# A change to a kernel

A Trainium2 kernel in raw Bass. Each change is traced through the code before it is run; then its result is given, and at the end why.

## The inputs

From the reference program:

~~~python
D_MODEL = 1024
BATCH = 1
SEQ = 256
DEPTH = 2
N_META = 16
RWKV_HEAD_DIM = 64
RWKV_WIDTH = D_MODEL // 4
RWKV_HEADS = RWKV_WIDTH // RWKV_HEAD_DIM
DECAY_LORA = 32
AAA_LORA = 32
GATE_LORA = 64
DIFF_QK_DIM = 64
DIFF_V_DIM = 2 * DIFF_QK_DIM
DIFF_WIDTH = D_MODEL // 2
DIFF_HEADS = DIFF_WIDTH // DIFF_V_DIM
CONV_WIDTH = D_MODEL - RWKV_WIDTH - DIFF_WIDTH
CONV_K = 3
ROPE_THETA = 500000.0
ROPE_DIM = DIFF_QK_DIM // 4
Q_BLOCK = 128
D_FF = 2816
N_EXPERTS = 8
TOP_K = 2
MOE_BLOCK = 256
N_DENSE = (DEPTH + 1) // 2
N_MOE = DEPTH // 2
NORM_EPS = 1e-6
RWKV_GN_EPS = 64e-5
SUBLN_EPS = 1e-5
NEG_INF = -1e30
RWKV_COLS = 3 * RWKV_WIDTH + DECAY_LORA + AAA_LORA + GATE_LORA
DIFF_COLS = 2 * DIFF_HEADS * 2 * DIFF_QK_DIM + DIFF_HEADS * DIFF_V_DIM
CONV_COLS = 3 * CONV_WIDTH
IN_COLS = RWKV_COLS + DIFF_COLS + CONV_COLS
kernel_name = "hymba_rwkv7_diffattn_shortconv_moe"
~~~

The reference program's inputs, by name, type and shape:

~~~text
x: float32 [1, 256, 1024]
meta_tokens: float32 [16, 1024]
mix_norm_g: float32 [2, 1024]
w_in: float32 [2, 1024, 3200]
tm_mu: float32 [2, 896]
tm_w0: float32 [2, 256]
tm_w_decay_up: float32 [2, 32, 256]
tm_a0: float32 [2, 256]
tm_w_a_up: float32 [2, 32, 256]
tm_w_g_up: float32 [2, 64, 256]
tm_k_k: float32 [2, 256]
tm_k_a: float32 [2, 256]
tm_r_k: float32 [2, 4, 64]
tm_gn_g: float32 [2, 256]
tm_gn_b: float32 [2, 256]
da_q_norm_g: float32 [2, 64]
da_k_norm_g: float32 [2, 64]
da_lambda_q1: float32 [2, 64]
da_lambda_k1: float32 [2, 64]
da_lambda_q2: float32 [2, 64]
da_lambda_k2: float32 [2, 64]
da_subln_g: float32 [2, 128]
sc_conv_w: float32 [2, 3, 256]
w_out: float32 [2, 1024, 1024]
ffn_norm_g: float32 [2, 1024]
ffn_w_gate: float32 [1, 1024, 2816]
ffn_w_up: float32 [1, 1024, 2816]
ffn_w_down: float32 [1, 2816, 1024]
router_w: float32 [1, 1024, 8]
moe_w_gate: float32 [1, 8, 1024, 2816]
moe_w_up: float32 [1, 8, 1024, 2816]
moe_w_down: float32 [1, 8, 2816, 1024]
~~~

## The kernel

This version passes the check below. Parts that the changes do not touch are left out, as marked.

~~~python
import math
from collections import namedtuple
from contextlib import ExitStack
import numpy as np
import concourse.bass as bass
from concourse import mybir
F32 = mybir.dt.float32
F32R = mybir.dt.float32r
I32 = mybir.dt.int32
U32 = mybir.dt.uint32
ALU = mybir.AluOpType
ACT = mybir.ActivationFunctionType
AXX = mybir.AxisListType.X
P = 128
D = 1024
DC = D // P
SEQ = 256
META = 16
T = SEQ + META
TILES = [(0, 128), (128, 128), (256, 16)]
OUT_TILES = [(META, 128), (META + 128, 128)]
NT = len(OUT_TILES)
# ... lines 23 to 26 left out
FF = 2816
FC = FF // P
NE = 8
TOPK = 2
IN_COLS = 3200
# ... lines 32 to 38 left out
CAP = 96
MAXO = (SEQ * TOPK) // CAP
NIT = NE + MAXO + 1
NFLAG = NE * (-(-SEQ // CAP) - 1)
SMALL_RING = 5
BIG_RING = 6
PARTS = 3
IN_PARTS = 2
SLOT = 2048
PIECE = 2 * P
# ... lines 49 to 55 left out
CONSTS = ["ident", "ones", "blk", "rope", "m16t", "m16", "moff", "m32s", "m32i", "causal", "tri"]
# ... lines 57 to 88 left out
def build(nc, A, out):
    ctx = ExitStack()
    with ctx:
        def sb(name, shape, dt=F32):
            return ctx.enter_context(nc.sbuf_tensor(name, shape, dt))
        def sems(*names):
            return namedtuple("Semaphores", names)(*(ctx.enter_context(nc.semaphore(n)) for n in names))
        ps = ctx.enter_context(nc.psum_tensor("ps", [P, 8, 512], F32))
        hT = sb("hT", [P, DC, T])
# ... lines 98 to 102 left out
        wide = CAP * -(-SEQ // CAP)
        cst = sb("cst", [P, P * len(CONSTS) + 3 * T + wide])
        C = namedtuple("Tables", CONSTS)(*(cst[:, P * k:P * k + P] for k in range(len(CONSTS))))
        o = P * len(CONSTS)
        cosT, sinT, resetT = (cst[:, o + k * T:o + (k + 1) * T] for k in range(3))
        iotaT = cst[:, o + 3 * T:o + 3 * T + wide]
        epsT = sb("epsT", [P, 3])
        msT = sb("msT", [P, 4 * T])
        rsT = sb("rsT", [P, 4 * T])
        small = sb("small", [P, 64])
# ... lines 113 to 133 left out
        sqT = carve(DC, T)
        used[0] = o_at = -(-used[0] // 8) * 8
        oT = carve(DC, T)
# ... lines 137 to 182 left out
        xm_hi, xm_lo = carve_parts("xm_hi", DC, CAP), carve_parts("xm_lo", DC, CAP)
# ... lines 184 to 189 left out
        oneh = carve(NT, CAP)
        gsel = carve(NT, 1)
        gslot = carve(1)
        lgS, sel, posx, gates, oh1, oh2, top8 = (carve(NT, NE) for _ in range(7))
# ... lines 194 to 197 left out
        tab = sb("tab", [1, 2, NIT], I32)
# ... lines 199 to 221 left out
        MIXN, FFNN = -(-IN_COLS // PIECE) + D // PIECE, 3 * FF // PIECE
        STATIC = 2 * MIXN + FFNN
        slot_of, prior, filled = [], [], [0] * BIG_RING
        last = [None] * BIG_RING
        load_value = []
# ... lines 227 to 239 left out
        per_item = [len(range(s, FFNN, BIG_RING)) for s in range(BIG_RING)]
        assert FFNN % PARTS == 0
        loaded = [ctx.enter_context(nc.semaphore(f"piece_in_slot{s}")) for s in range(BIG_RING)]
        S = sems(
            "consts_in", "params_act", "params_pool", "x_in", "lora_w_in", "out_stored", "router_in",
            "eps_set", "pads_zero", "vcol_mm", "vcol_ready", "vhalf_ready", "dve_chain", "pool_chain",
            "x_mm", "h_ready", "sq_ready", "nsum_mm", "root_ready", "kk_max", "rs_ready", "hn_ready",
            "proj_mm", "proj_act", "proj_dve",
            "shift_d", "hx_ready", "lora_act", "lora_sig", "lora_mm", "lora_out",
# ... lines 249 to 266 left out
        def freed(k):
            if MIXN <= k < MIXN + FFNN:
                return S.lo_ready, k - MIXN + 1
            l, q = (0, k) if k < MIXN else (1, k - MIXN - FFNN)
            n_in = -(-IN_COLS // PIECE)
# ... lines 272 to 287 left out
        def together(one, other):
            going = [one, other]
            while going:
                going = [g for g in going if next(g, "end") != "end"]
        LVM, LVA, LVD = (11, 8), (6, 5), (5, 3)
        HALVES = 6
        NORMS = 5
        tall = [(MIXG, A["mix_norm_g"].rearrange("l (c p) -> (l c) p", p=P)),
                (MU, A["tm_mu"].rearrange("l (c p) -> (l c) p", p=P)),
                (W0, A["tm_w0"].rearrange("l (c p) -> (l c) p", p=P)),
                (A0, A["tm_a0"].rearrange("l (c p) -> (l c) p", p=P)),
                (KK, A["tm_k_k"].rearrange("l (c p) -> (l c) p", p=P)),
                (KA, A["tm_k_a"].rearrange("l (c p) -> (l c) p", p=P)),
                (RK, A["tm_r_k"].rearrange("l (c a) n -> (l c) (a n)", a=2)),
# ... lines 302 to 310 left out
        def _(sp):
# ... lines 312 to 319 left out
            for stage in (mixer_loads(0),
                          ffn_loads(A["ffn_w_gate"][0], A["ffn_w_up"][0], A["ffn_w_down"][0]),
                          mixer_loads(1)):
                for src, width in stage:
# ... lines 324 to 326 left out
                    if MIXN <= k < MIXN + FFNN and SMALL_RING <= s:
                        sp.wait_ge(S.h_ready, 2 * DC)
                    dst = slot(s)[:, 0:width].rearrange("p (c n) -> p c n", c=src.shape[1])
                    sp.dma_start(dst, src).then_inc(loaded[s], 16)
                    k += 1
            def item_loads(i, expert, first, end):
                pieces = list(ffn_loads(*(A[n][0, expert] for n in ("moe_w_gate", "moe_w_up", "moe_w_down"))))
                for j in range(first, end):
                    src = pieces[j][0]
                    if j != 2 * FFNN // 3:
                        after = item_prior[j + 1 if j + 1 == 2 * FFNN // 3 else j]
                        sp.wait_ge(S.lo_ready, i * FFNN + (FFNN + after + 1))
                    dst = slot(j % BIG_RING).rearrange("p (c n) -> p c n", c=src.shape[1])
                    sp.dma_start(dst, src).then_inc(loaded[j % BIG_RING], 16)
            sp.wait_ge(S.wout_mm, 2 * DC)
            item_loads(0, 0, 0, PARTS)
            with sp.Fori(0, NE - 1) as i:
                item_loads(i, i, PARTS, SMALL_RING)
                sp.wait_ge(S.h_ready, 4 * DC)
                item_loads(i, i, SMALL_RING, FFNN)
                item_loads(i + 1, i + 1, 0, PARTS)
            sp.wait_ge(S.table_ready, 1)
# ... lines 349 to 360 left out
        def _(pool):
# ... lines 362 to 370 left out
            for first, half, src in halves:
                row = DEPTH * first
                pool.dma_start(vrow[row:row + DEPTH, 64 * half:64 * half + 64], src).then_inc(S.params_pool, 16)
            for k, eps in enumerate((NORM_EPS, GN_EPS, SUB_EPS)):
                pool.memset(epsT[:, k:k + 1], eps).then_inc(S.eps_set, 1)
            for l in range(DEPTH):
                pool.wait_ge(S.h_ready, DC * (2 * l + 1))
# ... lines 378 to 381 left out
                pool.tensor_tensor(sqT[:, 0:7, :], prev(RWKV_CH, 1, 7), cur(RWKV_CH, 7),
                                   ALU.subtract).then_inc(S.shift_d, 1)
# ... lines 384 to 395 left out
                pool.tensor_tensor(oT[:, 6:8, :], oT[:, 6:8, :], cur(BG_CH, 2), ALU.mult).then_inc(S.oc_ready, 1)
                qk_cosine(l, 1)
        @block.scalar
        def _(act):
            for first, src in tall:
                row = DEPTH * first
# ... lines 402 to 405 left out
            def lambdas():
                act.wait_ge(S.lam_mm, 2)
                act.activation(small[:, 2:4], ps[:, 3, 0:2], ACT.Exp).then_inc(S.lam_exp, 1)
                act.activation(small[:, 4:6], ps[:, 4, 0:2], ACT.Exp).then_inc(S.lam_exp, 1)
            def squares(idx):
                for k in range(2):
                    act.wait_ge(S.h_ready, DC * idx + 4 * (k + 1))
                    act.activation(sqT[:, 4 * k:4 * k + 4, :], hT[:, 4 * k:4 * k + 4, :],
                                   ACT.Square).then_inc(S.sq_ready, 1)
            def inverse_root(dst, tmp, src, scale, eps, logged, done, k):
                bias = {} if eps is None else {"bias": epsT[:, eps:eps + 1]}
                act.activation(tmp, src, ACT.Ln, scale=scale, **bias).then_inc(logged, 1)
                act.wait_ge(logged, k)
                act.activation(dst, tmp, ACT.Exp, scale=-0.5).then_inc(done, 1)
            def chunked(x, n):
                return x[:, 0:n * T].rearrange("p (c t) -> p c t", c=n)
            def norm_root(idx):
                act.wait_ge(S.nsum_mm, idx + 1)
                inverse_root(rsT[:, 0:T], msT[:, 0:T], ps[:, 7, 0:T], 1.0 / D, 0, S.root_ready, S.rs_ready,
                             NORMS * (idx // 2) + (1 if idx % 2 == 0 else NORMS))
            def in_high(l, q):
                k, n = (MIXN + FFNN) * l + q, min(PIECE, IN_COLS - PIECE * q)
                act.wait_ge(loaded[slot_of[k]], 16 * load_value[k])
                if q >= IN_PARTS:
                    act.wait_ge(S.proj_mm, NCH * l + 2 * (q - IN_PARTS) + 2)
                act.activation(wp_hi[:, q % IN_PARTS, 0:DC * n], slot(slot_of[k])[:, 0:DC * n],
# ... lines 432 to 509 left out
            def attention(l):
                def squares_gains(k):
                    act.activation(sqT[:, 4 * k:4 * k + 4, :], cur(Q_CH + 4 * k, 4), ACT.Square).then_inc(S.qk_sq, 1)
# ... lines 513 to 534 left out
                for u in range(14):
# ... lines 536 to 547 left out
                    if u >= 4 and u % 3 == 1:
                        h = u // 3 - 1
                        act.wait_ge(S.ob_mm, 4 * l + h + 1)
                        inverse_root(rsT[:, h * T:h * T + T], msT[:, h * T:h * T + T], ps[:, 3, 0:T], 1.0 / P, 2,
                                     S.ob_root, S.ob_inv, 4 * l + h + 1)
                    yield
            def output(l, h):
# ... lines 555 to 557 left out
                act.activation(sqT[:, h, :], oat[:, h, :], ACT.Square).then_inc(S.osq_ready, 1)
            def high(g, slot_no, value, parts):
                act.wait_ge(loaded[slot_no], value)
                if parts is not None:
                    act.wait_ge(S.parts_used, parts)
                act.activation(w_hi[:, g % PARTS, :], slot(slot_no), ACT.Copy).then_inc(S.hi_ready, 1)
# ... lines 564 to 569 stand in the diff
                    act.wait_ge(S.h_ready, DC * (2 * l + 1))
                squares(2 * l)
                in_high(l, 0)
                norm_root(2 * l)
# ... lines 574 to 584 left out
                for n in range(0, NCH, 2):
# ... lines 586 to 593 left out
                    if n == 16:
# ... lines 595 to 597 left out
                        inverse_root(rsT[:, 0:2 * T], msT[:, 0:2 * T], msT[:, 0:2 * T], 1.0, None, S.root_ready,
                                     S.rs_ready, NORMS * l + 2)
                together(rwkv(l), attention(l))
                squares(2 * l + 1)
                if l == 0:
# ... lines 603 to 609 left out
                    for j in range(FFNN):
# ... lines 611 to 617 left out
                        if j + PARTS < FFNN:
                            dense_high(j + PARTS)
                        if j % 2 and s < FC // 2:
                            act.wait_ge(S.hid_prod, s + 1)
                            act.activation(hd_hi[:, 2 * s:2 * s + 2, :], hmd[:, s % 2],
# ... lines 623 to 632 stand in the diff
                n = OUT_TILES[i][1]
                act.activation(hnTok[0:n, i, 0:512], ps[0:n, 2, :], ACT.Copy).then_inc(S.hntok_ready, 1)
                act.wait_ge(S.hntok_mm, k + 2)
# ... lines 636 to 642 stand in the diff
                    act.wait_ge(S.gather_mm, 2 * i + (half + 1))
                    act.activation(xm_hi[:, 4 * half:4 * half + 4, :],
                                   ps[:, 4 + half, 0:4 * CAP].rearrange("p (c t) -> p c t", c=4),
                                   ACT.Copy).then_inc(S.xm_hi_ready, 1)
            def slots_turned(i):
                act.wait_ge(S.oht_mm, i + 1)
                act.activation(ohT[0:CAP, :], ps[0:CAP, 6, 0:SEQ], ACT.Copy).then_inc(S.oht_ready, 1)
            gathered_high(0)
            slots_turned(0)
            act.wait_ge(S.table_ready, 1)
            n_items = act.value_load(ntab[0:1, 0:1], min_val=NE, max_val=NE + MAXO)
            act.preload_act_table(ACT.Silu)
            with act.Fori(0, n_items) as i:
                for j in range(FFNN):
                    s = j // 2
                    if j + PARTS < FFNN:
                        item_high(i, j + PARTS)
                    elif j < FFNN - 1:
                        item_high(i + 1, j + PARTS - FFNN)
                    if j % 2 and s < FC // 2:
                        act.wait_ge(S.parts_used, i * FFNN + (FFNN + j + 1))
# ... lines 664 to 672 left out
                act.wait_ge(S.parts_used, i * FFNN + 2 * FFNN)
                for z in range(2):
                    act.activation(y_hi[0:CAP, 512 * z:512 * z + 512], ps[0:CAP, 6 + z, :], ACT.Copy,
                                   scale=gslot[0:CAP, :]).then_inc(S.y_hi_ready, 1)
# ... lines 677 to 684 left out
        def _(dve):
# ... lines 686 to 692 left out
            def norm(idx, g):
                l = idx // 2
                dve.wait_ge(S.rs_ready, NORMS * l + (1 if idx % 2 == 0 else NORMS))
# ... lines 696 to 698 left out
            def in_low(l, q):
                k, n = (MIXN + FFNN) * l + q, min(PIECE, IN_COLS - PIECE * q)
                dve.wait_ge(S.wp_hi_ready, (NCH // 2 + 1) * l + q + 1)
                dve.tensor_tensor(wp_lo[:, q % IN_PARTS, 0:DC * n], slot(slot_of[k])[:, 0:DC * n],
                                  wp_hi[:, q % IN_PARTS, 0:DC * n], ALU.subtract).then_inc(S.wp_lo_ready, 1)
            def hx(l, c):
                dve.scalar_tensor_tensor(out=hxT[:, c, :], in0=sqT[:, c, :], scalar=vc(l, MU + c),
                                         in1=cur(c)[:, 0, :], op0=ALU.mult, op1=ALU.add).then_inc(S.hx_ready, 1)
            R, K, V = hxT[:, 0:2, :], hxT[:, 2:4, :], hxT[:, 4:6, :]
            def prep(l, n):
# ... lines 709 to 711 left out
                if n == 7:
# ... lines 713 to 715 left out
                    dve.tensor_scalar(lora[64:128, :], lora[64:128, :], 0.5, 0.5, ALU.mult,
                                      ALU.add).then_inc(S.lora_sig, 1)
# ... lines 718 to 744 left out
                if n == 17:
# ... lines 746 to 749 left out
                    dve.wait_ge(S.rs_ready, NORMS * l + 2)
# ... lines 751 to 776 left out
            def matrices(l, i):
# ... lines 778 to 780 left out
                def half(k):
# ... lines 782 to 793 left out
                dve.tensor_tensor(qm[0:n, :, 0:n], mt16[0:n, :, 0:n], bc(C.ident[0:n, 0:n], 4),
                                  ALU.add).then_inc(S.q1_ready, 1)
# ... lines 796 to 798 left out
                def add_to_q(need, have):
# ... lines 800 to 802 left out
                    dve.tensor_tensor(qm[0:n, :, 0:n], quad(6, n), qm[0:n, :, 0:n], ALU.add).then_inc(S.lvl_dve, 1)
# ... lines 804 to 833 left out
            def chain(l):
                dve.wait_ge(S.wt_act, 6 * l + 6)
                for c in range(NCHUNK):
# ... lines 837 to 854 left out
                    else:
                        step(dve.tensor_tensor(pst, stT[:, c], tail(PtT[:, :, CH * c + CH - 1], NR), ALU.mult))
                        dve.wait_ge(S.st_mm, 8 * l + c + 1)
                        dve.tensor_tensor(stT[:, c + 1], new, pst, ALU.add).then_inc(S.st_ready, 1)
                    dve.wait_ge(S.st_ready, 8 * l + c + 1)
                    yield
            def group_norm(l):
                dve.wait_ge(S.gn_mm, 2 * l + 1)
                dve.scalar_tensor_tensor(out=eT, in0=ps[:, 4:6, 0:T], scalar=-1.0 / NR, in1=eT, op0=ALU.mult,
                                         op1=ALU.add).then_inc(S.gn_cent, 1)
# ... lines 865 to 871 left out
                dve.tensor_tensor(oT[:, 0:2, :], eT, gT, ALU.mult).then_inc(S.oa_ready, 1)
                yield
            def qk_norm_rope(l, k):
# ... lines 875 to 882 left out
                dve.wait_ge(S.rs_ready, NORMS * l + 3 + k)
# ... lines 884 to 892 left out
            def softmax(l):
                def normalised(h):
                    at = slice(h * T, h * T + T)
                    dve.wait_ge(S.ob_inv, 4 * l + h + 1)
                    dve.scalar_tensor_tensor(out=oT[:, 2 + h, :], in0=oat[:, h, :], scalar=small[:, 8 + l:9 + l],
                                             in1=rsT[:, at], op0=ALU.mult, op1=ALU.mult).then_inc(S.ob_ready, 1)
# ... lines 899 to 906 left out
                def difference(u):
# ... lines 908 to 916 left out
                    dve.scalar_tensor_tensor(out=pd[0:n, b, 0:m], in0=prob[0:n, b, 0, 0:m], scalar=stat[0:n, b, 2:3],
                                             in1=scaled[0:n, 0:m], op0=ALU.mult,
                                             op1=ALU.subtract).then_inc(S.pd_ready, 1)
# ... lines 920 to 944 left out
            def low(g, slot_no):
                dve.tensor_tensor(w_lo[:, g % PARTS, :], slot(slot_no), w_hi[:, g % PARTS, :],
                                  ALU.subtract).then_inc(S.lo_ready, 1)
# ... lines 948 to 950 left out
            def item_low(i, j):
                dve.wait_ge(S.hi_ready, i * FFNN + (FFNN + j + 1))
                low(j, j % BIG_RING)
            for c in range(DC):
                dve.wait_ge(S.x_mm, c + 1)
                dve.tensor_copy(hT[:, c, :], ps[:, c % 2, 0:T]).then_inc(S.h_ready, 1)
# ... lines 957 to 960 left out
            for l in range(DEPTH):
# ... lines 962 to 964 left out
                dve.tensor_tensor(small[:, l:l + 1], vc(l, LAMQ), vc(l, LAMK), ALU.mult).then_inc(S.lam_prod, 1)
            def lambdas():
                dve.wait_ge(S.lam_exp, 2)
                step(dve.tensor_tensor(small[:, 6:8], small[:, 2:4], small[:, 4:6], ALU.subtract))
                for l in range(DEPTH):
                    step(dve.tensor_scalar(small[:, 6 + l:7 + l], small[:, 6 + l:7 + l], LAM_INIT[l], None, ALU.add))
            for l in range(DEPTH):
# ... lines 972 to 974 left out
                for c in range(DC):
                    dve.wait_ge(S.xp_hi_ready, DC * l + c + 1)
                    dve.tensor_tensor(xp_lo[:, c, :], hnT[:, c, :], xp_hi[:, c, :],
                                      ALU.subtract).then_inc(S.xp_lo_ready, 1)
# ... lines 979 to 983 left out
                    dve.tensor_copy(projT[:, n, 2:T + 2], ps[:, 1, 0:T]).then_inc(S.proj_dve, 1)
                    if n // 2 + IN_PARTS <= NCH // 2:
                        in_low(l, n // 2 + IN_PARTS)
                    prep(l, n)
# ... lines 988 to 994 stand in the diff
                if l == 0:
                    for c in range(DC):
                        dve.wait_ge(S.xd_hi_ready, c + 1)
                        dve.tensor_tensor(xd_lo[:, c, :], hnT[:, c, :], xd_hi[:, c, :],
                                          ALU.subtract).then_inc(S.xd_lo_ready, 1)
                    dense_low(1)
                    dense_low(2)
                    for j in range(FFNN):
# ... lines 1003 to 1008 left out
                        if j + PARTS < FFNN:
                            dense_low(j + PARTS)
                        if j % 2 and s < FC // 2:
                            dve.wait_ge(S.hd_hi_ready, s + 1)
                            dve.tensor_tensor(hd_lo[:, 2 * s:2 * s + 2, :], hmd[:, s % 2], hd_hi[:, 2 * s:2 * s + 2, :],
                                              ALU.subtract).then_inc(S.hd_lo_ready, 1)
                    for c in range(DC):
                        if c < DC - 1:
                            dve.wait_ge(S.down_mm, c + 1)
# ... lines 1018 to 1023 stand in the diff
                step(dve.max(top8[:, i, :], lgS[:, i, :]))
                step(dve.max_index(idx8[:, i, :], top8[:, i, :], lgS[:, i, :]))
            dve.tensor_tensor(gw[:, :, 1], top8[:, :, 1], top8[:, :, 0], ALU.subtract).then_inc(S.gap_ready, 1)
            step(dve.tensor_copy(fidx, idx8[:, :, 0:2]))
            for j, oh in ((0, oh1), (1, oh2)):
                step(dve.tensor_tensor(oh, bc(iotaT[:, 0:NE], NT), tail(fidx[:, :, j], NE), ALU.is_equal))
            dve.tensor_tensor(sel, oh1, oh2, ALU.add).then_inc(S.sel_ready, 1)
            dve.wait_ge(S.gap_exp, 1)
            step(dve.tensor_scalar(gw[:, :, 0], gw[:, :, 1], 1.0, None, ALU.add))
            step(dve.reciprocal(gw[:, :, 0], gw[:, :, 0]))
            step(dve.tensor_tensor(gw[:, :, 1], gw[:, :, 1], gw[:, :, 0], ALU.mult))
            for j, oh in ((0, oh1), (1, oh2)):
                step(dve.tensor_tensor(oh, oh, tail(gw[:, :, j], NE), ALU.mult))
            step(dve.tensor_tensor(gates, oh1, oh2, ALU.add))
            dve.wait_ge(S.pos_mm, 1)
# ... lines 1039 to 1045 stand in the diff
                step(dve.tensor_copy(ev[0:1, NE * r:NE * r + NE], iotaT[0:1, 0:NE]))
                step(dve.memset(ov[0:1, NE * r:NE * r + NE], float(CAP * (r + 1))))
            step(dve.tensor_tensor_scan(incl[0:1, :], C.ones[0:1, 0:NFLAG], flag[0:1, :], 0.0, ALU.mult, ALU.add))
            step(dve.memset(fsum[:], 0.0))
            step(dve.tensor_scalar(fsum[0:1, 1, NIT - 1:NIT], incl[0:1, NFLAG - 1:NFLAG], float(NE), None, ALU.add))
# ... lines 1051 to 1053 left out
            step(dve.tensor_tensor(eqg[0:1], bc(incl[0:1, :], MAXO), tail(iotaT[0:1, 1:1 + MAXO], NFLAG), ALU.is_equal))
            step(dve.tensor_copy(fsum[0:1, 0, 0:NE], iotaT[0:1, 0:NE]))
            for row, values in ((0, ev), (1, ov)):
                step(dve.tensor_tensor(pick[0:1], eqg[0:1], bc(values[0:1, :], MAXO), ALU.mult))
# ... lines 1058 to 1086 stand in the diff
                    s = j // 2
                    if j + PARTS < FFNN:
                        item_low(i, j + PARTS)
                    elif j + PARTS == FFNN:
                        item_low(i + 1, 0)
                    if j == FC + 2:
                        one_hot(i + 1)
                    if j % 2 and s < FC // 2:
                        dve.wait_ge(S.msilu_ready, i * (FC // 2) + (s + 1))
                        dve.tensor_tensor(hmTok[0:CAP, s % 2, :], ps[0:CAP, 2 + s % 2, 0:PIECE], sgm[0:CAP, s % 2, :],
                                          ALU.mult).then_inc(S.mhid_prod, 1)
                    if j % 2 and 1 <= s <= FC // 2:
                        dve.wait_ge(S.hm_hi_ready, i * (FC // 2) + s)
                        dve.tensor_tensor(hm_lo[:, 2 * s - 2:2 * s, :],
                                          ps[:, 4 + (s - 1) % 2, 0:2 * CAP].rearrange("p (c t) -> p c t", c=2),
                                          hm_hi[:, 2 * s - 2:2 * s, :], ALU.subtract).then_inc(S.hm_lo_ready, 1)
                for z in range(2):
                    dve.wait_ge(S.y_hi_ready, 2 * i + (z + 1))
                    dve.scalar_tensor_tensor(out=y_lo[0:CAP, 512 * z:512 * z + 512], in0=ps[0:CAP, 6 + z, :],
                                             scalar=gslot[0:CAP, :], in1=y_hi[0:CAP, 512 * z:512 * z + 512],
                                             op0=ALU.mult, op1=ALU.subtract).then_inc(S.y_lo_ready, 1)
                item_low(i + 1, 1)
                gathered_low(i + 1)
                for c in range(DC):
                    dve.wait_ge(S.scat_mm, DC * i + (c + 1))
                    dve.tensor_tensor(hT[:, c, META:T], ps[:, c % 4, 0:SEQ], hT[:, c, META:T],
                                      ALU.add).then_inc(S.h_item, 1)
                slot_gates(i + 1)
                item_low(i + 1, 2)
            for i, (t0, n) in enumerate(OUT_TILES):
# ... lines 1117 to 1119 left out
        def _(pe):
            mm = pe.matmul
            def group(out, pairs, start=True, stop=True, **kw):
                pairs = list(pairs)
                for k, (a, b) in enumerate(pairs):
                    ins = mm(out, a, b, start=start and k == 0, stop=stop and k == len(pairs) - 1, **kw)
                return ins
            def piece_view(k, n):
                return slot(slot_of[k])[:, 0:DC * n].rearrange("p (c n) -> p c n", c=DC)
            def norm_sum(idx):
                for c in range(DC):
                    if c % 4 == 0:
                        pe.wait_ge(S.sq_ready, 2 * idx + c // 4 + 1)
                    ins = mm(ps[:, 7, 0:T], C.ones, sqT[:, c, :], start=c == 0, stop=c == DC - 1)
                ins.then_inc(S.nsum_mm, 1)
            def project(l, n):
                q = n // 2
                width = min(PIECE, IN_COLS - PIECE * q)
                w = [x[:, q % IN_PARTS, 0:DC * width].rearrange("p (c n) -> p c n", c=DC) for x in (wp_hi, wp_lo)]
                if n % 2 == 0:
                    pe.wait_ge(S.wp_lo_ready, (NCH // 2 + 1) * l + q + 1)
# ... lines 1141 to 1150 left out
            def rwkv_lora(l):
# ... lines 1152 to 1154 left out
                for k, (a, b) in enumerate(((0, 32), (32, 64), (64, 128))):
                    for p in range(2):
                        ins = mm(ps[:, 2 + 2 * k + p, 0:T], lora_w[a:b, P * p:P * p + P], lora[a:b, :],
# ... lines 1158 to 1178 left out
            def matrices(l, i):
# ... lines 1180 to 1192 left out
                def half(k):
# ... lines 1194 to 1264 left out
            def chain(l):
                pe.wait_ge(S.wt_act, 6 * l + 6)
                for c in range(NCHUNK):
# ... lines 1268 to 1278 left out
                    for h in range(4):
                        p, q = h // 2, 64 * (h % 2)
                        mm(ps[q:q + 64, 6, 64 * p:64 * p + 64], tokBK[r:r + n, i, 1, 64 * h:64 * h + 64],
                           tokAV[r:r + n, i, 1, 64 * h:64 * h + 64], start=p == 0, stop=False, skip_group_check=True)
                    pe.wait_ge(S.u_ready, NCHUNK * l + c + 1)
                    for h in range(4):
                        p, q = h // 2, 64 * (h % 2)
                        ins = mm(ps[q:q + 64, 6, 64 * p:64 * p + 64], tokBK[r:r + n, i, 0, 64 * h:64 * h + 64],
                                 uTok[r:r + n, i, 64 * h:64 * h + 64], start=False, stop=True, skip_group_check=True)
                    ins.then_inc(S.st_mm, 1)
                    yield
            def outputs(l):
                pe.wait_ge(S.u_ready, NCHUNK * (l + 1))
                for h in range(4):
                    p, q = h // 2, 64 * (h % 2)
                    for i, (t0, n) in enumerate(TILES):
                        mm(ps[q:q + 64, 4 + h, t0:t0 + n], tokAV[0:n, i, 1, 64 * h:64 * h + 64], rkm[i][0:n, h, 0:n],
                           start=i == 0, stop=False, skip_group_check=True)
                        mm(ps[q:q + 64, 4 + h, t0:t0 + n], uTok[0:n, i, 64 * h:64 * h + 64], rbm[i][0:n, h, 0:n],
                           start=False, stop=False, skip_group_check=True)
                    for c in range(1, NCHUNK):
                        t0, n = CH * c, min(CH, T - CH * c)
                        ins = mm(ps[q:q + 64, 4 + h, t0:t0 + n], stT[q:q + 64, c, p, :], RtT[q:q + 64, p, t0:t0 + n],
                                 start=False, stop=True, skip_group_check=True)
# ... lines 1303 to 1314 stand in the diff
                yield
                for i in range(3):
                    yield from matrices(l, i)
                yield from chain(l)
                yield from outputs(l)
            def attention(l):
                yield
                for i, (t0, n) in enumerate(TILES):
                    for h in range(4):
                        ins = pe.transpose(ps[0:n, i, P * h:P * h + P], cur(V_CH + h)[:, 0, t0:t0 + n], C.ident)
                    ins.then_inc(S.vt_mm, 1)
                yield
                for k in range(2):
# ... lines 1328 to 1332 left out
                    head_sums(0, sqT[:, 4 * k:4 * k + 4, :], S.qk_mm)
                    yield
                    pe.wait_ge(S.qg_ready, 8 * l + 4 * k + 4)
                    pe.wait_ge(S.root_ready, NORMS * l + 3 + k)
# ... lines 1337 to 1354 left out
                def turn(u):
# ... lines 1356 to 1360 left out
                    for k in range(i + 1):
                        k0, kn = TILES[k]
                        ins = pe.transpose(ps[0:kn, 2, P * k:P * k + n], pd[0:n, u % 2, k0:k0 + kn], C.ident[0:n, 0:n])
                    ins.then_inc(S.pt_mm, 1)
                def values(h):
# ... lines 1366 to 1368 left out
                    for k, (k0, kn) in enumerate(TILES):
                        ins = mm(ps[:, 3, k0:T], vTok[0:kn, k, P * h:P * h + P], pT[0:kn, k, k0:T],
                                 start=k == 0, stop=k == 2, skip_group_check=True)
                    ins.then_inc(S.o_mm, 1)
                pe.wait_ge(S.qk_ready, 2 * l + 2)
                for u in range(14):
# ... lines 1375 to 1379 left out
                    if 1 <= u < 13:
                        turn(u - 1)
                    if u >= 4 and u % 3 == 1:
                        h = u // 3 - 1
# ... lines 1384 to 1402 stand in the diff
                for k, (a, b) in enumerate(pairs):
                    ins = mm(out, lhs[a], rhs[b], start=first and k == 0, stop=last and k == 2)
                return ins
            def weights(j, width):
                return [w[:, j % PARTS, :].rearrange("p (c n) -> p c n", n=width) for w in (w_hi, w_lo)]
            pe.wait_ge(S.consts_in, 16)
            pe.wait_ge(S.x_in, 64)
            for c in range(DC):
                if c >= 2:
                    pe.wait_ge(S.h_ready, c - 1)
                for i, (t0, n) in enumerate(TILES):
                    ins = pe.transpose(ps[:, c % 2, t0:t0 + n], xTok[0:n, i, P * c:P * c + P], C.ident[0:n, 0:n])
# ... lines 1415 to 1419 left out
            pe.transpose(ps[:, 2, 0:nr], vrow[0:nr, :], C.ident[0:nr, 0:nr]).then_inc(S.vcol_mm, 1)
            pe.wait_ge(S.lam_prod, DEPTH)
            mm(ps[:, 3, 0:DEPTH], C.ones[0:64, :], small[0:64, 0:DEPTH], start=True, stop=True).then_inc(S.lam_mm, 1)
            mm(ps[:, 4, 0:DEPTH], C.ones[64:P, :], small[64:P, 0:DEPTH], start=True, stop=True).then_inc(S.lam_mm, 1)
# ... lines 1424 to 1479 left out
            for i, (t0, n) in enumerate(OUT_TILES):
                ins = group(ps[0:n, 0, NE * i:NE * i + NE], ((hnT[:, c, t0:t0 + n], router[:, c, :])
                                                             for c in range(DC)))
            ins.then_inc(S.lg_mm, 1)
            for k in range(2 * NT):
                i, half = k // 2, k % 2
                t0, n = OUT_TILES[i]
                if k >= 2:
                    pe.wait_ge(S.hntok_ready, k - 1)
                for c in range(4):
                    ins = pe.transpose(ps[0:n, 2 + half, P * c:P * c + P], hnT[:, 4 * half + c, t0:t0 + n], C.ident)
                ins.then_inc(S.hntok_mm, 1)
            pe.wait_ge(S.sel_ready, 1)
            for i, (t0, n) in enumerate(OUT_TILES):
                group(ps[0:n, 1, NE * i:NE * i + NE],
                      [(C.ones[:, 0:n], sel[:, j, :]) for j in range(i)] + [(C.tri[0:n, 0:n], sel[0:n, i, :])])
# ... lines 1496 to 1502 stand in the diff
                    ins = group(ps[:, 4 + c // 4, CAP * (c % 4):CAP * (c % 4) + CAP],
                                ((hnTok[0:n, i, P * c:P * c + P], oneh[0:n, i, :])
                                 for i, (t0, n) in enumerate(OUT_TILES)))
                    if c % 4 == 3:
                        ins.then_inc(S.gather_mm, 1)
            def turn_slots():
                for i, (t0, n) in enumerate(OUT_TILES):
                    ins = pe.transpose(ps[0:CAP, 6, t0 - META:t0 - META + n], oneh[0:n, i, :], C.ident[0:n, 0:n])
                ins.then_inc(S.oht_mm, 1)
                group(ps[0:CAP, 7, 0:1], ((oneh[0:n, i, :], gsel[0:n, i, :]) for i, (t0, n) in enumerate(OUT_TILES))
# ... lines 1513 to 1518 stand in the diff
                for j in range(FFNN):
                    pe.wait_ge(S.lo_ready, it * FFNN + (FFNN + j + 1))
                    s, z = j // 2, j % 2
                    if j < 2 * pairs:
                        w = weights(j, PIECE)
                        if z == 0 and s >= 2:
                            pe.wait_ge(S.mhid_prod, it * pairs + (s - 1))
                        if s < 2:
                            pe.wait_ge(S.h_item, it * DC + (5, 7, 7, 8)[j])
                        for c in range(DC):
                            if j == 0 and c % 4 == 0:
                                pe.wait_ge(S.xm_lo_ready, 2 * it + (c // 4 + 1))
                            ins = split_products(ps[0:CAP, 2 * z + s % 2, 0:PIECE], [x[:, c, :] for x in (xm_hi, xm_lo)],
                                                 [x[:, c, :] for x in w], c == 0, c == DC - 1)
                    else:
                        w = weights(j, D)
                        if j == 2 * pairs:
                            pe.wait_ge(S.oht_ready, it + 1)
                            pe.wait_ge(S.gslot_ready, it + 1)
# ... lines 1538 to 1554 left out
                for c in range(DC):
# ... lines 1556 to 1559 left out
                    if c >= 4:
                        pe.wait_ge(S.h_item, DC * it + (DC + c - 3))
# ... lines 1562 to 1565 left out
            pe.wait_ge(S.h_item, n_items * DC + DC)
# ... lines 1567 to 1586 left out
~~~

## The check

Each version is built for the chip and then run in the instruction-level simulator with its race detector on. The run must end, and the outputs must be finite and agree with the reference within bounds. A version can fail by a data race, a semaphore race, a deadlock, NaN or inf, wrong values, a read of memory that it has not written, or a refusal by the build. The simulator fills memory that was never written with NaN and refuses most reads of bytes that still belong to an earlier tile.

## Change 1, to the kernel above

~~~diff
--- before.py
+++ after.py
@@ -564,6 +564,10 @@
             def dense_high(j):
                 k = MIXN + j
                 high(j, slot_of[k], 16 * load_value[k], j - PARTS + 1 if j >= PARTS else None)
+            def item_high(i, j):
+                q = j % BIG_RING
+                high(j, q, i * (16 * per_item[q]) + 16 * (filled[q] + j // BIG_RING + 1),
+                     i * FFNN + (FFNN + j - PARTS + 1))
             for l in range(DEPTH):
                 log_exp_table()
                 if l:
@@ -623,10 +627,7 @@
                                            ACT.Copy).then_inc(S.hd_hi_ready, 1)
                 else:
                     norm_root(3)
-            def item_high(i, j):
-                q = j % BIG_RING
-                high(j, q, i * (16 * per_item[q]) + 16 * (filled[q] + j // BIG_RING + 1),
-                     i * FFNN + (FFNN + j - PARTS + 1))
+                    item_high(0, 0)
             for k in range(0, 2 * NT, 2):
                 act.wait_ge(S.hntok_mm, k + 1)
                 i = k // 2
@@ -636,7 +637,7 @@
                 act.activation(hnTok[0:n, i, 512:1024], ps[0:n, 3, :], ACT.Copy).then_inc(S.hntok_ready, 1)
             act.wait_ge(S.gap_ready, 1)
             act.activation(gw[:, :, 1], gw[:, :, 1], ACT.Exp).then_inc(S.gap_exp, 1)
-            for j in range(PARTS):
+            for j in range(1, PARTS):
                 item_high(0, j)
             def gathered_high(i):
                 for half in range(2):
@@ -988,7 +989,7 @@
                 together(rwkv(l), attention(l))
                 for c in range(DC):
                     dve.wait_ge(S.wout_mm, DC * l + c + 1)
-                    dve.tensor_tensor(hT[:, c, :], ps[:, c % 2, 0:T], hT[:, c, :], ALU.add).then_inc(S.h_ready, 1)
+                    dve.tensor_tensor(hT[:, c, :], ps[:, c, 0:T], hT[:, c, :], ALU.add).then_inc(S.h_ready, 1)
                 if l == 0:
                     dense_low(0)
                 norm(2 * l + 1, FFNG)
@@ -1018,6 +1019,7 @@
                         else:
                             dve.wait_ge(S.parts_used, FFNN)
                         dve.tensor_tensor(hT[:, c, :], ps[:, c, 0:T], hT[:, c, :], ALU.add).then_inc(S.h_ready, 1)
+            item_low(0, 0)
             dve.wait_ge(S.lg_mm, 1)
             step(dve.tensor_copy(lgS, ps[:, 0, 0:NT * NE].rearrange("p (i e) -> p i e", e=NE)))
             for i in range(NT):
@@ -1039,7 +1041,33 @@
             step(dve.tensor_copy(posx, ps[:, 1, 0:NT * NE].rearrange("p (i e) -> p i e", e=NE)))
             step(dve.scalar_tensor_tensor(out=posx, in0=posx, scalar=1.0, in1=sel, op0=ALU.add, op1=ALU.mult))
             step(dve.tensor_scalar(posx, posx, -1.0, None, ALU.add))
+            def one_hot(k):
+                if k is None:
+                    e, first = 0, 0
+                else:
+                    e = dve.value_load(tab[0:1, 0, bass.ds(k, 1)], min_val=0, max_val=NE - 1)
+                    first = dve.value_load(tab[0:1, 1, bass.ds(k, 1)], min_val=0, max_val=wide - CAP)
+                for i, (t0, n) in enumerate(OUT_TILES):
+                    dve.tensor_scalar(oneh[0:n, i, :], iotaT[0:n, bass.ds(first, CAP)], posx[0:n, i, bass.ds(e, 1)],
+                                      None, ALU.is_equal)
+                dve.tensor_copy(gsel, gates[:, :, bass.ds(e, 1)]).then_inc(S.oneh_ready, 1)
+            def gathered_low(i):
+                for half in range(2):
+                    dve.wait_ge(S.xm_hi_ready, 2 * i + (half + 1))
+                    dve.tensor_tensor(xm_lo[:, 4 * half:4 * half + 4, :],
+                                      ps[:, 4 + half, 0:4 * CAP].rearrange("p (c t) -> p c t", c=4),
+                                      xm_hi[:, 4 * half:4 * half + 4, :], ALU.subtract).then_inc(S.xm_lo_ready, 1)
+            def slot_gates(i):
+                dve.wait_ge(S.gslot_mm, i + 1)
+                dve.tensor_copy(gslot[0:CAP, :], ps[0:CAP, 7, 0:1]).then_inc(S.gslot_ready, 1)
+            assert PARTS == 3
             step(dve.tensor_copy(cnt[0:1, 0:NE], ps[0:1, 1, NT * NE:(NT + 1) * NE]))
+            one_hot(None)
+            dve.tensor_copy(small[:, 10:11], small[:, 9:10]).then_inc(S.h_item, DC)
+            gathered_low(0)
+            for j in range(1, PARTS):
+                item_low(0, j)
+            slot_gates(0)
             for r in range(NFLAG // NE):
                 step(dve.tensor_scalar(flag[0:1, NE * r:NE * r + NE], cnt[0:1, 0:NE], float(CAP * (r + 1)), None,
                                        ALU.is_gt))
@@ -1058,29 +1086,6 @@
                 step(dve.tensor_reduce(fsum[0:1, row, NE:NE + MAXO], pick[0:1], AXX, ALU.add))
             dve.tensor_copy(tab[:], fsum[:]).then_inc(S.table_ready, 1)
             dve.wait_ge(S.table_ready, 1)
-            def one_hot(k):
-                e = dve.value_load(tab[0:1, 0, bass.ds(k, 1)], min_val=0, max_val=NE - 1)
-                first = dve.value_load(tab[0:1, 1, bass.ds(k, 1)], min_val=0, max_val=wide - CAP)
-                for i, (t0, n) in enumerate(OUT_TILES):
-                    dve.tensor_scalar(oneh[0:n, i, :], iotaT[0:n, bass.ds(first, CAP)], posx[0:n, i, bass.ds(e, 1)],
-                                      None, ALU.is_equal)
-                dve.tensor_copy(gsel, gates[:, :, bass.ds(e, 1)]).then_inc(S.oneh_ready, 1)
-            def gathered_low(i):
-                for half in range(2):
-                    dve.wait_ge(S.xm_hi_ready, 2 * i + (half + 1))
-                    dve.tensor_tensor(xm_lo[:, 4 * half:4 * half + 4, :],
-                                      ps[:, 4 + half, 0:4 * CAP].rearrange("p (c t) -> p c t", c=4),
-                                      xm_hi[:, 4 * half:4 * half + 4, :], ALU.subtract).then_inc(S.xm_lo_ready, 1)
-            def slot_gates(i):
-                dve.wait_ge(S.gslot_mm, i + 1)
-                dve.tensor_copy(gslot[0:CAP, :], ps[0:CAP, 7, 0:1]).then_inc(S.gslot_ready, 1)
-            assert PARTS == 3
-            one_hot(0)
-            dve.tensor_copy(small[:, 10:11], small[:, 9:10]).then_inc(S.h_item, DC)
-            for j in range(PARTS):
-                item_low(0, j)
-            gathered_low(0)
-            slot_gates(0)
             n_items = dve.value_load(ntab[0:1, 0:1], min_val=NE, max_val=NE + MAXO)
             with dve.Fori(0, n_items) as i:
                 for j in range(FFNN):
@@ -1303,12 +1308,16 @@
                     if h == 3:
                         ins.then_inc(S.y_mm, 1)
                     yield
+                project_early(l, 0)
                 pe.wait_ge(S.y_sb, 2 * l + 2)
                 head_sums(4, eT, S.gn_mm)
+                project_early(l, 1)
                 yield
                 pe.wait_ge(S.gn_sq, l + 1)
                 head_sums(6, cumT, S.gn_mm)
-                yield
+                project_early(l, 2)
+                yield
+                project_early(l, 3)
                 yield
             def rwkv(l):
                 token_rows(l)
@@ -1384,19 +1393,29 @@
                         pe.wait_ge(S.osq_ready, 4 * l + h + 1)
                         mm(ps[:, 3, 0:T], C.ones, sqT[:, h, :], start=True, stop=True).then_inc(S.ob_mm, 1)
                     yield
+            EARLY = 4
+            def w_out_chunk(l, d):
+                k = (MIXN + FFNN) * l + -(-IN_COLS // PIECE) + d // 2
+                if d % 2 == 0:
+                    pe.wait_ge(loaded[slot_of[k]], 16 * load_value[k])
+                return piece_view(k, PIECE)[:, :, P * (d % 2):P * (d % 2) + P]
+            def project_early(l, d):
+                if d == 0:
+                    pe.wait_ge(S.oc_ready, l + 1)
+                    pe.wait_ge(S.ob_ready, 4 * l + 4)
+                w = w_out_chunk(l, d)
+                group(ps[:, d, 0:T], ((w[:, c, :], oT[:, c, :]) for c in range(2, DC)), stop=False,
+                      skip_group_check=True)
             def project_out(l):
                 pe.wait_ge(S.oa_ready, l + 1)
-                pe.wait_ge(S.oc_ready, l + 1)
-                pe.wait_ge(S.ob_ready, 4 * l + 4)
                 for d in range(DC):
-                    k = (MIXN + FFNN) * l + -(-IN_COLS // PIECE) + d // 2
-                    w = piece_view(k, PIECE)
-                    if d % 2 == 0:
-                        pe.wait_ge(loaded[slot_of[k]], 16 * load_value[k])
-                    if d >= 2:
-                        pe.wait_ge(S.h_ready, DC * (2 * l + 1) + d - 1)
-                    ins = group(ps[:, d % 2, 0:T], ((w[:, c, P * (d % 2):P * (d % 2) + P], oT[:, c, :])
-                                                    for c in range(DC)))
+                    if d < EARLY:
+                        k = (MIXN + FFNN) * l + -(-IN_COLS // PIECE) + d // 2
+                        w = piece_view(k, PIECE)[:, :, P * (d % 2):P * (d % 2) + P]
+                    else:
+                        w = w_out_chunk(l, d)
+                    ins = group(ps[:, d, 0:T], ((w[:, c, :], oT[:, c, :]) for c in range(2 if d < EARLY else DC)),
+                                start=d >= EARLY, skip_group_check=True)
                     ins.then_inc(S.wout_mm, 1)
             def split_products(out, lhs, rhs, first, last, swap=False):
                 pairs = ((0, 0), (0, 1), (1, 0))
@@ -1496,7 +1515,6 @@
             group(ps[0:1, 1, NT * NE:(NT + 1) * NE], [(C.ones[0:n, 0:1], sel[0:n, i, :]) for i, (t0, n) in enumerate(OUT_TILES)]
                   ).then_inc(S.pos_mm, 1)
             pe.wait_ge(S.hntok_ready, 2 * NT)
-            pe.wait_ge(S.table_ready, 1)
             def gather(i):
                 pe.wait_ge(S.oneh_ready, i + 1)
                 for c in range(DC):
@@ -1513,6 +1531,7 @@
                       ).then_inc(S.gslot_mm, 1)
             gather(0)
             turn_slots()
+            pe.wait_ge(S.table_ready, 1)
             n_items = pe.value_load(ntab[0:1, 0:1], min_val=NE, max_val=NE + MAXO)
             with pe.Fori(0, n_items) as it:
                 pairs = FC // 2
~~~

### Trace

1. Hunks in order.
- ACT: `item_high` moves above the layer loop. `item_high(0, 0)` is now called after `norm_root(3)`, and the later loop starts at 1. Touches `w_hi` part 0, `loaded`, `parts_used`, `hi_ready`.
- DVE: the mixer residual add reads `ps[:, c, 0:T]`, banks 0..7, instead of `c % 2`.
- DVE: `item_low(0, 0)` comes before the `lg_mm` wait. `one_hot(None)`, the `h_item` increment, `gathered_low(0)`, `item_low` 1..2 and `slot_gates(0)` come before the table is built.
- PE: `outputs` calls `project_early(l, 0..3)`, banks 0..3, contraction chunks 2..7, left open. `project_out` finishes d = 0..3 with chunks 0..1 and does d = 4..7 whole in banks 4..7. Its `h_ready` wait is gone.
- PE: the `table_ready` wait moves behind `gather(0)` and `turn_slots()`.

2. ACT, `item_high(0, 0)`. With FFNN = 3*2816/256 = 33, it waits `parts_used` for 33+0-3+1 = 31. Part 0 was last used by dense piece 30 (30 % 3 = 0), whose release is count 31. The name is defined before its call. `hi_ready` rises in order 34, 35, 36, since j = 1 and 2 follow later on the same queue. This closes.

3. DVE, `item_low(0, 0)` waits `hi_ready` 34. Its `w_lo` part 0 was read by dense piece 30. The last dense residual add already waited `parts_used` for FFNN = 33 on this queue. The `lo_ready` order 0, 1, 2 is kept, and the SP thresholds do not change.

4. DVE, `one_hot(None)`: e = 0 and first = 0 are plain integers, which is what table entry 0 held (`fsum[0:1, 0, 0:NE]` is the iota and its first offset is zeroed). `posx` and `gates` were written through `step` before. `gather(0)` waits `oneh_ready` 1, and `gathered_high(0)` waits `gather_mm`. ACT does `item_high` 1 and 2 earlier, and these depend on loads rather than on `gathered_low`. No circle appears. The `h_item` increment of 8 follows the `cnt` copy, the last early read of bank 1. PE j = 0..3 waits 5, 7, 7, 8, all met. `ntab` is still guarded by `table_ready` on PE before `value_load`.

5. `project_early`, banks 0..3. Do attention reads still run there? `project_early(l, 0)` waits `ob_ready` 4l+4. `normalised(3)` waits `ob_inv`, which comes from the `inverse_root` read of `ps[:, 3]`. That chain passes through `ob_mm`, `osq_ready` and the value product, which needs the turned probabilities in bank 2 and the scores before them. So banks 0..3 are quiet. Operand chunks 2..5 come from `ob_ready` and 6..7 from `oc_ready`.

6. Could that wait block its own producer? PE must have issued attention's last `ob_mm` at u = 13 before `outputs` reaches its fifth segment. Attention takes 36 turns. The rwkv stream has a first turn, three `matrices`, the nine chunk turns that the 8l+c counts imply, and four head turns. The number of yields in `matrices` is left out, as is the DVE placement of `normalised(3)` ahead of `group_norm`. The printed lines neither show nor exclude a circle; the lengths suggest attention ends first.

7. The open groups. Bank 0 gets start at c = 2, then `head_sums(4, ...)` and `head_sums(6, ...)` go to other banks. Then c = 0..1 arrive with `start=False`. The Trainium skill's PSUM page says a start matmul clears the bits of its own bank only, so banks 0..3 keep theirs and the sum accumulates. The weights are in the loaded slots, because d = 0 and d = 2 waited for them in `w_out_chunk`. The slots are released through the later `wout_mm`.

8. Banks 4..7 in `project_out`, d = 4..7. Earlier readers are group norm's reads of banks 4:6 and of the variance sums in 6 and 7. All precede `oa_ready` l+1, which `project_out` waits for first. This closes.

9. Who next writes these banks after d = 7? `norm_sum(2l+1)` writes `ps[:, 7, 0:T]`, the same bytes as project chunk 7. For l = 0, idx = 1:
- c = 0 waits `sq_ready` 2*1+0+1 = 3.
- ACT raises 3 in `squares(1)`, k = 0, after `act.wait_ge(S.h_ready, 8*1 + 4)` = 12.
- `h_ready` is 8 after the input and becomes 12 once the DVE has added chunks 0..3.
- The DVE then adds chunks 4..7, and its read of `ps[:, 7, 0:T]` is the add that takes `h_ready` to 16.

So at `sq_ready` 3 PE may issue the norm matmul with `start=True` into bank 7, while the DVE's read of bank 7 is known only to come later. PE's own queue orders project d = 7 before the norm matmul, but nothing there orders the DVE read. The wait for the second half (`sq_ready` 4, from `h_ready` 16) stands only before c = 4, after four writes.

10. Is there another edge? Before the change, d = 7 sat in bank 1 and bank 7 was free of the projection. `project_out` had waits up to `h_ready` 8(2l+1)+6, and even those are now removed. The caller of `norm_sum(2l+1)` is in left-out lines that the diff does not alter. An extra wait there, such as one on `h_ready`, would close it, and the old layout gave no reason for one. `wout_mm` goes from PE to DVE only.

11. Trips by time: four DVE adds of 272 PSUM columns take about 1.6 us by the Trainium skill's VectorE PSUM row. ACT's square of 4*272 = 1088 elements takes about 1.1 us. The overwrite can truly come before or onto the read, giving a PSUM collision or a lost chunk 7. For l = 1, idx = 3: c = 0 needs `sq_ready` 7, from `h_ready` 28, while the read of bank 7 belongs to 32. The gap is the same.

12. Weighing: the bank 7 pair in layer 0 is unordered on every schedule and is met before any MoE change. Wrong values would be its consequence, but the race detector should name the pair first. The possible deadlock of step 6 stays unproven and less likely. The forecast is a data race between `norm_sum`'s first matmuls and the residual add of chunk 7.

Verdict before the run: it fails with a data race (chance of passing: 8 in 100).

### Result

The version failed with a data race.

~~~text
PsumBankConflict: PSUM bank conflict (core 0): DVE READ(ps) and the earlier PE WRITE(ps) both use PSUM bank 7, partitions 0-31, and nothing orders them: the earlier instruction is PE instruction #1218 and engine DVE is only synchronized with PE instructions through #1217.
Prior Instruction I-5034 :  PE Matmult wait:S[sq_ready]>=3 out=[dt.float32@ps_set+3584:[[4096, 128], [1, 272]]] in=[dt.float32@arena_set+6850:[[33216, 128], [1, 272]], dt.float32@cst_set+128:[[2512, 128], [1, 128]]] start_tensor_calc=True stop_tensor_calc=False tile_size=(128, 128) tile_position=(0, 0) 
Current Instruction I-2477 : DVE TensorTensor wait:S[wout_mm]>=8 out=[dt.float32@hT_set+1904:[[2176, 128], [1, 272]]] in=[dt.float32@ps_set+3584:[[4096, 128], [1, 272]], dt.float32@hT_set+1904:[[2176, 128], [1, 272]]] op=AluOpType.add  update:S[h_ready]++1
~~~

## Trying a fix

Step 9 found this fault. PE #1218 is the first `norm_sum(1)` matmul, waiting `sq_ready` 3 and writing bank 7 (`ps_set+3584`); the DVE read waiting `wout_mm` 8 is the chunk 7 add. Chunk 7 must leave bank 7; bank 0, read first, keeps the half-by-half norm.

~~~diff
--- before.py
+++ after.py
@@ -990,5 +990,5 @@
                 for c in range(DC):
                     dve.wait_ge(S.wout_mm, DC * l + c + 1)
-                    dve.tensor_tensor(hT[:, c, :], ps[:, c, 0:T], hT[:, c, :], ALU.add).then_inc(S.h_ready, 1)
+                    dve.tensor_tensor(hT[:, c, :], ps[:, c % (DC - 1), 0:T], hT[:, c, :], ALU.add).then_inc(S.h_ready, 1)
                 if l == 0:
                     dense_low(0)
@@ -1415,5 +1415,7 @@
                     else:
                         w = w_out_chunk(l, d)
-                    ins = group(ps[:, d, 0:T], ((w[:, c, :], oT[:, c, :]) for c in range(2 if d < EARLY else DC)),
+                    if d == DC - 1:
+                        pe.wait_ge(S.h_ready, DC * (2 * l + 1) + 1)
+                    ins = group(ps[:, d % (DC - 1), 0:T], ((w[:, c, :], oT[:, c, :]) for c in range(2 if d < EARLY else DC)),
                                 start=d >= EARLY, skip_group_check=True)
                     ins.then_inc(S.wout_mm, 1)
~~~

Bank 7 is no longer touched by the projection, in either layer. Chunk 7 writes bank 0 only after `h_ready` 9 or 25, which follows the chunk 0 read; that add needs only the first `wout_mm`, so no circle forms. Banks 1..6 are rewritten after the norm in the printed lines. The remaining risk is a later fault in the early expert work or an arena overlap in left-out lines, which the first stop hid. Chance of passing: 80 in 100.

The patched version passed the check.

The pass confirms that moving chunk 7 to bank 0 behind `h_ready` 9 or 25 closes the reported pair without a circle; the patched version was not run on a chip. It cures the fault, keeps the half-by-half norm, and gives up only projecting chunk 7 before chunk 0 is added. A fuller wait in `norm_sum` would also serve. "Banks 1..6 are rewritten after the norm in the printed lines" partly guesses: layer 0's next writers are left out.

## Why change 1 failed

The deciding rule is the checker's and the Trainium skill's PSUM page's: a PE write and a DVE read of one bank and quadrant need an order. In the passing kernel the mixer add used `c % 2`, so bank 7 held no projection. The dense add did use it, but ACT first waits `DC * (2 * l + 1)` = 24 before norm 2. On a chip an overlap is a `PSUM_COLLISION` with wrong reads, and an earlier `start=True` write overwrites chunk 7.

The trace in hindsight. Step 9 decided it. Step 10 rested partly on the unprinted caller of `norm_sum`; the message settles that no closing wait stands there. Step 6 left a possible circle open; the patched version keeps the same `project_early` calls and passed, so the run shows no deadlock there. Step 11's layer 1 gap (28 against 32) is sound arithmetic, though the message names only layer 0. One remark in step 10 is false: `wout_mm` does not go to the DVE only, since the SP queue also has `sp.wait_ge(S.wout_mm, 2 * DC)`. That wait holds back weight loads and does not order the bank 7 pair, so the forecast stands.

To carry over. When a residual add moves from two alternating PSUM banks to one bank per chunk, list the next writer of each new bank and compare the count its wait implies with the count raised by that bank's last read. A wait for the first half of the chunks does not cover the last chunk's bank.
